# A change to a kernel

A Trainium2 kernel in raw Bass. Each change is traced through the code before it is run; then its result is given, and at the end why.

## The inputs

From the reference program:

~~~python
D_MODEL = 1024
BATCH = 1
SEQ = 1024
DEPTH = 1
ML_H = 4
ML_HD = D_MODEL // 8
ML_W = ML_H * ML_HD
ML_CONV = 4
ML_CHUNK = 64
ATT_H = 8
ATT_KV = 2
ATT_HD = 64
ATT_W = ATT_H * ATT_HD
WINDOW = 128
ATT_BLOCK = WINDOW
ROPE_THETA = 10000.0
MIX_W = ML_W + ATT_W
IN_COLS = 4 * ML_W + 2 * ML_H + ATT_W + 2 * ATT_KV * ATT_HD
D_FF = 2816
FFN_CONV = 3
N_MOD = 6
RMS_EPS = 1e-6
HEAD_DIM = 64
N_Q_HEADS = 8
N_KV_HEADS = 2
Q_PER_KV = N_Q_HEADS // N_KV_HEADS
ATTN_WIDTH = N_Q_HEADS * HEAD_DIM
KV_WIDTH = N_KV_HEADS * HEAD_DIM
ROPE_PAIRS = HEAD_DIM // 4
Q_BLOCK = 128
POOL_WINDOWS = (2, 4, 8, 16)
N_POOL_GROUPS = len(POOL_WINDOWS)
POOL_WIDTH = D_MODEL - ATTN_WIDTH
POOL_GROUP_DIM = POOL_WIDTH // N_POOL_GROUPS
MIX_WIDTH = ATTN_WIDTH + POOL_WIDTH
IN_WIDTH = ATTN_WIDTH + 2 * KV_WIDTH + POOL_WIDTH
D_FF_2 = ((8 * D_MODEL // 3 + 255) // 256) * 256
GRID_W = 64
EPS = 1e-6
_drawn_inputs = setup_inputs
def setup_inputs(seed=0):
    out = dict(first_inputs(seed))
    for name, value in second_inputs(seed + 1).items():
        if name != "x":
            out[name + "_2"] = value
    return out
def setup_inputs(seed=0):
    import zlib
    import numpy as np
    out = dict(_drawn_inputs(seed))
    spreads = {}
    factors = {'pre_mix_g': 3.751,
     'ml_conv_b': 8.0,
     'ml_i_b': 200.0,
     'ml_norm_g': 7.46,
     'attn_sinks': 8.0,
     'attn_norm_g': 4.042,
     'post_mix_g': 3.787,
     'pre_ffn_g': 2.773,
     'ffn_conv_b': 6.994,
     'post_ffn_g': 3.962,
     'norm1_g_2': 2.774,
     'q_norm_g_2': 8.0,
     'k_norm_g_2': 8.0,
     'pool_b_2': 6.442,
     'pool_scale_2': 3.127,
     'norm2_g_2': 7.709}
    for name, (base, spread) in spreads.items():
        noise = np.random.default_rng([zlib.crc32(name.encode()), seed]).standard_normal(out[name].shape)
        drawn = base * np.exp(spread * noise) if base else spread * noise
        out[name] = __import__('jax').numpy.asarray(drawn.astype(out[name].dtype))
    for name, factor in factors.items():
        out[name] = (out[name] * factor).astype(out[name].dtype)
    return out
~~~

## The kernel

This version passes the check below. Parts that the changes do not touch are left out, as marked.

~~~python
import math
from contextlib import ExitStack
import concourse.bass as bass
from concourse import mybir
F32 = mybir.dt.float32
F32R = mybir.dt.float32r
ALU = mybir.AluOpType
ACT = mybir.ActivationFunctionType
AX = mybir.AxisListType
P = 128
D = 1024
T = 1024
DK = D // P
NB = T // P
HALF = 512
FF = 2816
FT = FF // P
ML_H = 4
ML_W = ML_H * P
GATE_COL = 4 * ML_W
# ... lines 21 to 30 left out
N_FF = 3 * FT
# ... lines 32 to 48 left out
class At:
    def __init__(self, off, i=None, per=0):
        self.off, self.i, self.per = off, i, per
    def __add__(self, k):
        return At(self.off + k, self.i, self.per)
    def val(self, mul=1, add=0):
        return self.off * mul + add if self.i is None else self.i * (self.per * mul) + (self.off * mul + add)
    def half(self, mul=1, add=0):
        return At(self.off // 2, self.i, self.per // 2).val(mul, add)
# ... lines 58 to 69 left out
        self.eng, self.sem, self.n, self.box = eng, sem, start[0], start
# ... lines 71 to 74 left out
    def wait(self, back=0):
# ... lines 76 to 80 left out
def block_kernel(nc, a, out):
    ctx = ExitStack()
    with ctx:
# ... lines 84 to 86 left out
        def sem(name):
            if name not in sems:
                sems[name] = cleared.pop() if cleared else ctx.enter_context(nc.semaphore(name))
            return sems[name]
# ... lines 91 to 94 left out
                def _(pool):
                    for n in old:
                        pool.sem_clear(sems[n])
# ... lines 98 to 115 left out
        with nc.sbuf_tensor("chunk_work", [P, DK * T], F32) as chunk_work:
# ... lines 117 to 119 left out
        cbuf = sb("cbuf", [P, 4, T])
        gateF = sb("gateF", [P, DK, 64])
        FREE_KB = 71
        ATT_KB = 6
        with nc.sbuf_tensor("arena_lead", [P, (FREE_KB - 32 - ATT_KB) * 256], F32), \
             nc.sbuf_tensor("query_operand", [P, ATT_KB * 256], F32R) as att_r, \
             nc.sbuf_tensor("hid_hi", [P, 4, T], F32R) as hidhi, \
             nc.sbuf_tensor("hid_lo", [P, 4, T], F32R) as hidlo:
            pass
        arena = sb("arena", [P, FREE_KB * 256])
        def ar(kb, *shape):
            n = 1
            for s in shape:
                n *= s
            v = arena[:, kb * 256:kb * 256 + n]
            if len(shape) == 2:
                return v.rearrange("p (a b) -> p a b", b=shape[1])
            return v
# ... lines 138 to 144 stand in the diff
        up_free = sem("up_free")
        s_dve, s_pool = sem("dve_step"), sem("pool_step")
        dve_n, pool_n = [0], [0]
        n_up = [0]
        def load(sp, w, src):
# ... lines 150 to 152 left out
            if len(src.shape) == 3:
                dst = dst.rearrange("p (k c) -> p k c", k=DK)
            sp.dma_start(dst, src).then_inc(loaded[w.off % RAW], 16)
        def split_hi(act, w):
            act.wait_ge(loaded[w.off % RAW], w.half(16, 16))
            act.wait_ge(used, w.val(add=1))
            nc.scalar.activation(whi[:, w.off % RING, :], raw[:, w.off % RAW, :], ACT.Copy).then_inc(hi_done, 1)
        def split_lo(dve, w):
            dve.wait_ge(hi_done, w.val(add=1 + RAW))
            nc.vector.tensor_tensor(wlo[:, w.off % RING, :], raw[:, w.off % RAW, :],
                                    whi[:, w.off % RING, :].bitcast(F32), ALU.subtract).then_inc(lo_done, 1)
# ... lines 164 to 167 left out
        def ff_source(w, base, wg, wv, v0, wd):
            r = w.off - base
            if r < 4:
                kind, pair = r, 0
            elif r >= N_FF - 2:
                kind, pair = 4 + r - (N_FF - 2), FT - 2
            else:
                g, kind = (r - 4) // 6, (r - 4) % 6
# ... lines 176 to 207 left out
        def projection(name, base, kinds, act_evac, dve_evac, lead=None, pe_tile=None, pe_more=None, act_more=None,
# ... lines 209 to 211 left out
            def steps(eng, body):
# ... lines 213 to 219 left out
            with nc.Block(name) as block:
                @block.sync
                def _(sp):
                    if lead:
                        lead.sp(sp)
                    if sp_first:
                        sp_first(sp)
                    off, end = 4, 0
                    for c, kind in kinds:
                        end += c
                        if end > off:
                            def fetch(t, off=off):
                                load(sp, t + (base + off), tile_source(t + (base + off)))
                                if sp_tile:
                                    sp_tile(sp, t.off + off)
                            repeat(sp, end - off, 4, fetch)
                            off = end
                    for k in range(4):
                        load(sp, At(base + n + k), tile_source(At(base + n + k)))
                @block.tensor
                def _(pe):
                    def body(t, kind):
                        if lead and t.i is None and t.off < 2:
                            if t.off == 0:
                                lead.pe_pair(pe, base)
                        else:
                            pe.wait_ge(up_free, t.val(add=u0 + 1))
                            product(pe, up[t.off % 2], t + base)
                        if pe_tile:
                            pe_tile(pe, t)
                    if lead:
                        lead.pe(pe)
                    steps(pe, body)
                    if pe_more:
                        pe_more(pe)
                @block.scalar
                def _(act):
                    def body(t, kind):
                        if not (lead and t.i is None and t.off < 2):
                            split_hi(act, t + (base + AHEAD))
                        multiplied(act, t + base)
                        act_evac(act, kind, t)
                    if lead:
                        for t in range(2):
                            split_hi(act, At(t + base + AHEAD))
                        lead.act(act)
                    steps(act, body)
                    if act_more:
                        act_more(act)
                @block.vector
                def _(dve):
                    def body(t, kind):
                        if not (lead and t.i is None and t.off < 2):
                            split_lo(dve, t + (base + AHEAD))
                        dve_evac(dve, kind, t)
                    if lead:
                        for t in range(2):
                            split_lo(dve, At(t + base + AHEAD))
                        lead.dve(dve)
                    steps(dve, body)
                if pool_prog:
                    @block.gpsimd
                    def _(pool):
                        pool_prog(pool)
# ... lines 284 to 326 left out
        squares, x_sums = ar(32, DK, T), up[0][:, :]
# ... lines 328 to 344 left out
        with nc.Block("setup") as block:
# ... lines 346 to 370 left out
            def _(sp):
# ... lines 372 to 377 left out
                for name, k in PAR_ROWS:
                    if not name.startswith("pad"):
                        src = srcs[name] if name in srcs else a[name].rearrange("a (j p) -> (a j) p", p=P)
# ... lines 381 to 402 left out
                for g in range(2):
                    src = a["w_in"][0].rearrange("(k p) c -> p k c", p=P)[:, :, GATE_COL + 4 * g:GATE_COL + 4 * g + 4]
# ... lines 405 to 483 left out
        class Norm:
# ... lines 485 to 533 left out
            def dve(self, dve):
                src, y, last = self.src, self.y, self.rounds - 1
# ... lines 536 to 583 left out
        decay = col_space[:, P:P + ML_H * NB].rearrange("p (h c) -> p h c", c=NB)
        m0 = small[0:ML_H, 44:52]
        rows_dram = nc.dram_tensor("gate_rows", (ML_H, T), F32, kind="Internal").ap()
        KEY_SCALE = math.log(float(P) ** -0.5)
# ... lines 588 to 593 stand in the diff
        ROPED = (0, 2, 3, 4, 5)
        def kind_of(t):
            return "qkv" if t < 6 else "conv" if t < 14 else "v" if t < 18 else "o"
        def chunks(row):
            return row.rearrange("h (c t) -> h c t", t=P)
# ... lines 599 to 604 left out
        with nc.Block("w_in") as block:
            @block.sync
            def _(sp):
                norm_mix.sp(sp)
                sp.dma_start(cos_1, a["rope"][:, 0, :]).then_inc(tables_in, 16)
                sp.dma_start(sin_1, a["rope"][:, 1, :]).then_inc(tables_in, 16)
                for t in range(4, N_IN + 4):
                    load(sp, At(t), tile_source(At(t)))
                    for n in late_at(t - 2):
                        if n == 0:
                            sp.wait_ge(rope_step, 3 * len(ROPED))
                        if n >= 3:
                            sp.wait_ge(late_added, n - 2)
                        sp.dma_start(late_row[n % 3], ada_rows(ADA_FIRST + n // DK, n % DK))\
                          .then_inc(late_loaded[n % 3], 16)
# ... lines 620 to 662 left out
            def _(act):
                for t in range(2):
                    split_hi(act, At(t + AHEAD))
                norm_mix.act(act)
# ... lines 667 to 672 stand in the diff
                        if t >= 4:
                            act.wait_ge(spilled[t % 4], 16)
                        nc.scalar.activation(c, acc, ACT.Copy).then_inc(up_free, 1)
                        act.wait_ge(up_free, t + 3)
# ... lines 677 to 683 stand in the diff
                        nc.scalar.activation(qk[:, t - 6, :], c, ACT.Silu).then_inc(conv, 1)
                    elif kind == "v":
                        if t == 14:
                            act.wait_ge(rows_stored, 16)
                            act.wait_ge(g_pe, 1)
                        nc.scalar.activation(vt[:, t - 14, :], acc, ACT.Copy).then_inc(up_free, 1)
# ... lines 690 to 709 left out
            def _(dve):
# ... lines 711 to 754 left out
                for t in range(N_IN):
# ... lines 756 to 774 left out
                    if t == 7:
# ... lines 776 to 778 left out
                        nc.vector.tensor_copy(decay[:, :, :].rearrange("p h c -> p (h c)"),
                                              gates_out[:, P:P + ML_H * NB]).then_inc(g_dve, 1)
                    for m in late_at(t):
# ... lines 782 to 785 left out
                        elif seg >= 2:
# ... lines 787 to 791 left out
                    if t == N_IN - 1:
                        dve.wait_ge(late_done, 6 - ADA_FIRST)
                        for c, gain, seg in ((1, "post_mix_g", 2), (2, "pre_ffn_g", 4), (3, "post_ffn_g", 5)):
# ... lines 795 to 814 stand in the diff
        VA = P + 1
        work_at = [0]
# ... lines 817 to 830 left out
        qa = ar(16, 4, T)
        ka, va = ar(32, T), ar(36, T)
        kvq = ar(16, 6, T)
        rows_in = [sem(f"chunk_rows{i}") for i in range(NB // 2)]
        gate_in, kvq_in = [sem("chunk_gates0"), sem("chunk_gates1")], sem("chunk_kvq")
        c_turned, c_tokens, c_arg, c_exp, c_weights, c_values, c_gain = (
            sem("chunk_" + x) for x in ("turned", "tokens", "exponents", "exps", "weights", "values", "gains"))
        c_main, c_update, c_out = (sem("chunk_" + x) for x in ("outputs", "update", "out_turned"))
        c_state, c_zero, c_num, c_den, c_sq, c_var, c_log, c_rstd, c_scaled, c_done = (
            sem("chunk_" + x) for x in ("state", "zero", "numerators", "den", "squares", "var", "logs", "rstd", "scaled",
                                        "done"))
        with nc.Block("ml_chunks") as block:
# ... lines 843 to 845 left out
            def _(sp):
                for c in range(0, NB, 2):
                    two = slice(c * P, (c + 2) * P)
                    sp.dma_start(row_bc[:, :, two], rows_dram[:, two].partition_broadcast(P)).then_inc(rows_in[c // 2], 16)
                    if c == 0:
                        for b in range(2):
                            sp.dma_start(gate_tok[b], spill[:, 0:4, tok(b)]).then_inc(gate_in[b], 16)
                for c in range(2, NB):
# ... lines 854 to 860 stand in the diff
                def values(c):
                    pool.wait_ge(c_tokens, c + 1)
# ... lines 863 to 881 left out
            def _(act):
                def tokens(c):
                    act.wait_ge(c_turned, c + 1)
                    if c >= 2:
                        act.wait_ge(c_update, c - 1)
                        act.wait_ge(c_main, c - 1)
                    nc.scalar.activation(key_tok[c % 2], ps_k, ACT.Copy)
                    nc.scalar.activation(value_tok[c % 2][:, :, 0:P], ps_v, ACT.Copy).then_inc(c_tokens, 1)
# ... lines 890 to 901 left out
                def rstd(c):
# ... lines 903 to 972 left out
            def _(dve):
# ... lines 974 to 1040 left out
                for c in range(NB):
# ... lines 1042 to 1048 left out
                    if c + 2 < NB:
                        exponents(c + 2)
                    variance(c)
                    if c:
                        gated(c - 1)
                scale(NB - 1)
# ... lines 1055 to 1061 stand in the diff
            nkc = NB if full else 2
            wk = nkc * P
            ptile = ML_H * P
            vblocks = NB + pad // P
# ... lines 1066 to 1071 left out
            qsts = [v.rearrange("p (j s t) -> p j s t", s=2, t=P) for v in (att_r[:, 0:1024], gflat)]
# ... lines 1073 to 1081 left out
            otmp = cbuf[:, 2, 0:512]
            prob = [cbuf[:, 0, :], cbuf[:, 1, :]]
            st = sb(name + "_stats", [P, 2, 24])
# ... lines 1085 to 1091 stand in the diff
                    for g in range(2):
                        for r in range(2):
                            nc.scalar.activation(khh[64 * r:64 * r + 64, g, pad:kn], ka[64 * g:64 * g + 64, :],
                                                 ACT.Copy).then_inc(S["keys"], 1)
                def act_values(self, act):
                    for c in range(NB):
                        act.wait_ge(S["vturned"], c + 1)
                        nc.scalar.activation(vall[:, c + pad // P, :, 64:128],
                                             up[c % 2][:, 0:P].rearrange("p (g d) -> p g d", g=2),
                                             ACT.Copy).then_inc(S["vhi"], 1)
                def dve_keys(self, dve):
# ... lines 1103 to 1108 left out
                    dve.wait_ge(S["keys"], 4)
# ... lines 1110 to 1127 left out
            else:
                with nc.Block(name + "_keys") as block:
                    @block.scalar
                    def _(act):
                        keys = Keys()
                        keys.act_keys(act)
                        keys.act_values(act)
                    @block.vector
                    def _(dve):
                        keys = Keys()
                        keys.dve_keys(dve)
                        keys.dve_values(dve)
                    @block.tensor
                    def _(pe):
                        Keys().pe(pe)
            ps_t = down[0]
            ps_o = [down[1][:, 0:512], down[1][:, 512:1024] if full else down[1][:, 0:512]]
            def query_blocks(eng, ahead, body):
                ahead()
                body(At(0), True)
                with eng.Fori(0, 3) as i:
                    body(At(1, i, 2), True)
                    body(At(2, i, 2), True)
                body(At(7), False)
            def norm(n, e):
                return (n, e) if e < per_n else (n + 1, e - per_n)
            def unit(n, e):
                return At(n.off * per_n + e, n.i, n.per * per_n)
            def group(n, e):
                return At(n.off * 2 + e // units, n.i, n.per * 2)
            def ge(eng, s, at, add=0):
                if at.off + add > 0:
                    eng.wait_ge(s, at.val(add=add))
            def tokens(n):
                return bass.ds(n.val(P), P)
# ... lines 1163 to 1171 left out
            def gr_before(n, e):
                if e > 0:
                    return group(n, e - 1) if closes(e - 1) else None
                return None if n.off == 0 and n.i is None else group(n, 0) + (-1)
            def group_under(n, e):
                if not full:
                    return gr_before(n, e)
                if e < units and n.off == 0 and n.i is None:
                    return None
                return group(n, e) + (-1)
            def gr_closed(n, e):
                if not full:
                    return gr_before(n, e)
# ... lines 1185 to 1200 stand in the diff
                        act.wait_ge(S["neg_max"], u.val(add=1))
                        ge(act, S["turned"], At(2 * u.off, u.i, 2 * u.per), -2)
                        if full:
                            nc.scalar.activation(prob[sl], up[sl][:, :], ACT.Exp, scale=SC, bias=st[:, sl, 4:5],
                                                 accum_out=st[:, sl, 8:9]).then_inc(S["exp"], 1)
                        else:
                            for r in range(4):
                                nc.scalar.activation(prob[sl][:, r * wk:(r + 1) * wk], up[sl][:, r * wk:(r + 1) * wk],
                                                     ACT.Exp, scale=SC, bias=st[:, sl, 4 + r:5 + r],
                                                     accum_out=st[:, sl, 8 + r:9 + r])
# ... lines 1211 to 1222 stand in the diff
                            if e % units == 0:
                                ge(act, S["pv"], gr, -1)
                            for h in range(2):
                                act.wait_ge(S["turned"], u.val(2, h + 1))
                                nc.scalar.activation(half_of(pths[(e // units) % 2], e, h), half_src(h),
                                                     ACT.Copy).then_inc(S["p_hi"], 1)
                            if gr_closed(n, e) is not None:
                                copy_out(gr_closed(n, e))
                        if not more:
                            copy_out(group(n, per_n - 1))
                    def copy_out(gr):
                        act.wait_ge(S["pv"], gr.val(add=1))
                        ge(act, S["out"], gr)
                        nc.scalar.activation(otmp[0:64, :], ps_o[side(gr)][64:128, :], ACT.Copy).then_inc(S["out_copy"], 1)
                    query_blocks(act, ahead, body)
                @block.gpsimd
                def _(pool):
                    def band(n):
                        ge(pool, S["pv"], At(2 * n.off, n.i, 2 * n.per), -2)
                        nc.gpsimd.tensor_copy(vband[n.off % 2],
                                              lflat[:, bass.ds(n.val(384), 768)]).then_inc(S["band"], 1)
# ... lines 1244 to 1246 left out
                    def body(n, more):
                        for e in range(per_n):
                            u, sl = unit(n, e), e % 2
                            pool.wait_ge(S["recip"], u.val(add=1))
                            q = 1 if full else 4
                            p = prob[sl].rearrange("p (r k) -> p r k", k=T // q)
                            nc.gpsimd.tensor_tensor(p, p, st[:, sl, 16:16 + q].unsqueeze(2).to_broadcast([P, q, T // q]),
                                                    ALU.mult).then_inc(S["scaled"], 1)
                        if not full and more:
                            band(n + 1)
                    query_blocks(pool, ahead, body)
                @block.tensor
                def _(pe):
# ... lines 1260 to 1267 stand in the diff
                            g, h = e // 4, e
                            for hf in range(2):
                                ks = slice(hf * HALF, (hf + 1) * HALF)
# ... lines 1271 to 1273 left out
                        else:
                            mask = 0 if n.off == 0 and n.i is None else 1
                            keys = bass.ds(n.val(P), 2 * P)
# ... lines 1277 to 1288 left out
                    def turn(n, e):
                        u, sl = unit(n, e), e % 2
                        pe.wait_ge(S["scaled"], u.val(add=1))
                        for h in range(2):
                            ge(pe, S["p_lo"], At(2 * u.off + h, u.i, 2 * u.per), -1)
                            for k in range(4):
                                src = prob[sl][:, (4 * h + k) * P:(4 * h + k + 1) * P] if full else \
# ... lines 1296 to 1318 left out
                    def body(n, more):
                        for e in range(per_n):
                            if e + 2 < per_n or more:
                                scores(n, e + 2)
                            turn(n, e)
                            if group_under(n, e) is not None:
                                if full:
                                    part = e % units
                                    values(group_under(n, e), 1 - e // units, unit(n, e) + (-1),
                                           range(2 * part, 2 * part + 2))
                                else:
                                    values(gr_before(n, e), ((e - 1) // units) % 2, unit(n, e) + (-1))
                        if not more:
                            values(group(n, per_n - 1), 1, unit(n, per_n - 1))
# ... lines 1333 to 1345 stand in the diff
                        q = 1 if full else 4
                        steps = 1 if full else 3
                        mx, ng, sk = (st[:, sl, 4 * i:4 * i + q] for i in (0, 1, 3))
                        dve.wait_ge(S["scores"], u.val(add=1))
                        nc.vector.tensor_reduce(mx, up[sl].rearrange("p (r k) -> p r k", k=wk), AX.X, ALU.max)\
                          .then_inc(S["stat"], 1)
                        dve.wait_ge(S["stat"], u.val(steps, 1))
                        if not full:
                            nc.vector.tensor_tensor(mx, mx, sinks[:, 4 * e:4 * e + 4], ALU.max).then_inc(S["stat"], 1)
                            dve.wait_ge(S["stat"], u.val(steps, 2))
                            nc.vector.tensor_tensor(sk, sinks[:, 4 * e:4 * e + 4], mx, ALU.subtract)\
                              .then_inc(S["stat"], 1)
                            dve.wait_ge(S["stat"], u.val(steps, 3))
                            nc.vector.tensor_scalar(sk, sk, SC, None, ALU.mult)
                        nc.vector.tensor_scalar(ng, mx, -SC, None, ALU.mult).then_inc(S["neg_max"], 1)
                    def reciprocals(n, e):
# ... lines 1362 to 1364 left out
                        dve.wait_ge(S["exp"], u.val(add=1))
                        if not full:
                            nc.vector.tensor_tensor(su, su, sk, ALU.add).then_inc(S["sum"], 1)
                            dve.wait_ge(S["sum"], u.val(add=1))
                        nc.vector.reciprocal(rc, su).then_inc(S["recip"], 1)
                    def split_probs(n, e):
                        u = unit(n, e)
                        i = (e // units) % 2
                        for h in range(2):
                            dve.wait_ge(S["p_hi"], u.val(2, h + 1))
                            nc.vector.tensor_tensor(half_of(ptls[i], e, h), half_src(h),
                                                    half_of(pths[i], e, h).bitcast(F32), ALU.subtract)\
                              .then_inc(S["p_lo"], 1)
                    def outputs(n, gr, g):
                        dve.wait_ge(S["out_copy"], gr.val(add=1))
                        for half in range(2):
                            o_ = ps_o[side(gr)][0:64, :].rearrange("p (j s t) -> p j s t", s=2, t=P)[:, :, half, :]
                            t_ = otmp[0:64, :].rearrange("p (j s t) -> p j s t", s=2, t=P)[:, :, half, :]
                            ins = nc.vector.tensor_tensor(qa[64 * half:64 * half + 64, 2 * g:2 * g + 2, tokens(n)],
# ... lines 1384 to 1397 stand in the diff
                                maxima(n, e + 2)
                            split_probs(n, e)
                            gr = gr_closed(n, e)
                            if gr is not None and full:
                                outputs(n if e >= units else n + (-1), gr, 1 - e // units)
                            elif gr is not None:
                                outputs(n if e else n + (-1), gr, ((e - 1) // units) % 2)
                        if not more:
                            outputs(n, group(n, per_n - 1), 1)
# ... lines 1407 to 1413 stand in the diff
                self.squared, self.summed, self.log_done, self.rstd_done = (
                    sem("mix_" + x) for x in ("squares", "sums", "logs", "rstd"))
                self.product = sem("mix_products")
                self.op_hi, self.op_lo = sem("mix_hi"), sem("mix_lo")
            def tile(self, j):
                return hml[:, j, :] if j < 4 else qa[:, j - 4, :]
            def sp(self, sp):
                pass
            def act(self, act):
                def hi(j):
                    nc.scalar.activation(hhi[:, j, :], self.tile(j), ACT.Copy).then_inc(self.op_hi, 1)
                r = cbuf[:, 0, :]
                for j in range(4):
                    nc.scalar.activation(cbuf[:, j, :], self.tile(4 + j), ACT.Square).then_inc(self.squared, 1)
                hi(0)
                hi(1)
                act.wait_ge(self.summed, 4)
# ... lines 1431 to 1444 left out
            def dve(self, dve):
                def lo(j):
# ... lines 1447 to 1490 left out
        def feed_forward(name, base, y, conv_gelu, lead, x_again=None, y_squares=None):
# ... lines 1492 to 1514 left out
            with nc.Block(name) as block:
                @block.sync
                def _(sp):
                    def fetch(w):
                        load(sp, w, tile_source(w))
                    def middle(g):
                        for k in range(6):
                            fetch(tile_no(g, k))
                    def last():
                        for k in range(6):
                            w = base + N_FF - 2 + k
                            if w < N_TILES:
                                fetch(At(w))
                        if x_again:
                            sp.wait_ge(used, base + N_FF - 2 + RING)
                            sp.dma_start(x_back, x_park).then_inc(x_again, 16)
                    each_group(sp, lambda: lead.sp(sp), middle, last)
# ... lines 1532 to 1703 left out
                    def _(pool):
                        add_squares(pool, y_squares[0], y_squares[1])
# ... lines 1706 to 1713 left out
        PADT = T + 16
# ... lines 1715 to 1720 left out
        class Pooling:
# ... lines 1722 to 1728 left out
            def means(self, pool):
# ... lines 1730 to 1739 left out
                for g in range(4):
                    w, half, span = 2 << g, 1 << g, PADT
# ... lines 1742 to 1769 left out
            def act(self, act):
                for g in range(4):
                    act.wait_ge(self.product, g + 1)
                    nc.scalar.activation(pool_u[:, g, :], up[g % 2][:, :], ACT.Identity, bias=coef[:, 32 + g:33 + g],
# ... lines 1774 to 1782 stand in the diff
            with nc.Block("w_in_2") as block:
                @block.sync
                def _(sp):
                    norm1_2.sp(sp)
                    pooling.sp(sp)
                    sp.dma_start(cos_t, a["rope"][:, 2, :]).then_inc(tables, 16)
# ... lines 1789 to 1794 stand in the diff
                        pe.wait_ge(squared, n + 1)
                        if n:
                            pe.wait_ge(logs, n)
                        for hf in range(2):
                            tok = slice(hf * HALF, (hf + 1) * HALF)
                            mm = nc.tensor.matmul(down[0][:, tok], pairF[:, :], cbuf[:, 2 + n % 2, tok], start=True, stop=True)
                        mm.then_inc(summed, 1)
                    def rotate(n):
                        pe.wait_ge(normed, n + 1)
                        if n:
                            pe.wait_ge(stepped, 3 * n - 2)
# ... lines 1806 to 1808 left out
                        mm.then_inc(turned, 1)
# ... lines 1810 to 1828 left out
                    keys.pe(pe)
                @block.scalar
                def _(act):
                    def root(n):
                        r = cbuf[:, 2 + n % 2, :]
                        act.wait_ge(summed, n + 1)
# ... lines 1835 to 1846 stand in the diff
                            g = t - 2
                            nc.scalar.activation(padded[g][:, 8:8 + T], acc, ACT.Copy)
                            nc.scalar.activation(pool_u[:, g, :], acc, ACT.Copy).then_inc(up_free, 1)
                            act.wait_ge(up_free, base + t + 3)
                            act.sem_inc(pooling.given, 1)
                        else:
                            nc.scalar.activation(row_of(t), acc, ACT.Copy).then_inc(up_free, 1)
                        if t in ROPED2:
                            n = ROPED2.index(t)
                            act.wait_ge(up_free, base + t + 3)
                            if n >= 2:
                                act.wait_ge(normed, n - 1)
                            nc.scalar.activation(cbuf[:, 2 + n % 2, :], row_of(t), ACT.Square).then_inc(squared, 1)
                        if t == 2:
# ... lines 1861 to 1870 stand in the diff
                        row = row_of(ROPED2[n])
                        dve.wait_ge(roots, n + 1)
                        nc.vector.scalar_tensor_tensor(out=row, in0=row, scalar=kg if n == 0 else qg, in1=cbuf[:, 2 + n % 2, :],
                                                       op0=ALU.mult, op1=ALU.mult).then_inc(normed, 1)
                    def rope(n):
                        row = row_of(ROPED2[n])
                        if n == 0:
                            dve.wait_ge(tables, 32)
                        else:
                            dve.wait_ge(stepped, 3 * n)
                        dve.wait_ge(turned, n + 1)
                        nc.vector.tensor_tensor(cbuf[:, 0, :], down[1][:, :], sin_t, ALU.mult).then_inc(stepped, 1)
# ... lines 1883 to 1894 stand in the diff
                            rope(0)
                        if t >= 7:
                            head_norm(t - 6)
# ... lines 1898 to 1909 stand in the diff
            n_up[0] += N_IN2
        attention("attn2", True, stage=in2_stage)
        class Operands:
            def __init__(self):
                self.op_hi, self.op_lo = sem("mix2_hi"), sem("mix2_lo")
            def tile(self, j):
                return qa[:, j, :] if j < 4 else pool_u[:, j - 4, :]
# ... lines 1917 to 1922 left out
            def act(self, act):
                for j in range(DK):
                    nc.scalar.activation(hhi[:, j, :], self.tile(j), ACT.Copy).then_inc(self.op_hi, 1)
# ... lines 1926 to 1954 left out
            def _(pe):
                for b in range(NB):
                    if b >= 2:
                        pe.wait_ge(o_copy, b - 1)
                    for k in range(DK):
                        mm = nc.tensor.transpose(up[b % 2][:, k * P:(k + 1) * P], xt[:, k, b * P:(b + 1) * P], identF[:, :])
                    mm.then_inc(o_turn, 1)
            @block.scalar
            def _(act):
                for b in range(NB):
                    act.wait_ge(o_turn, b + 1)
                    nc.scalar.activation(rows[:, b, :], up[b % 2][:, :], ACT.Copy).then_inc(o_copy, 1)
            @block.sync
            def _(sp):
                for b in range(NB):
                    sp.wait_ge(o_copy, b + 1)
                    sp.dma_start(out_v[b], rows[:, b, :]).then_inc(o_out, 16)
                sp.wait_ge(o_out, 16 * NB)
# ... lines 1973 to 1976 left out
def position_tables():
# ... lines 1978 to 1984 left out
    row = ((t // 64).astype(f)[None, :] * inv[:, None]).astype(f)
# ... lines 1986 to 2008 left out
~~~

## The check

Each version is built for the chip and then run in the instruction-level simulator with its race detector on. The run must end, and the outputs must be finite and agree with the reference within bounds. A version can fail by a data race, a semaphore race, a deadlock, NaN or inf, wrong values, a read of memory that it has not written, or a refusal by the build. The simulator fills memory that was never written with NaN and refuses most reads of bytes that still belong to an earlier tile. The race detector takes semaphore waits and drains, with what follows from them, as order. Queue order serves between TensorE's matmuls and transposes, except in the row-tile case below; on another engine it does not order a compute instruction's write after an earlier compute instruction's read, whatever the distance. It also counts as data races, when nothing orders them, two engines on one PSUM bank and 32-partition quadrant, reads included; two matmuls from different row tiles of one tiling mode into one bank and quadrant; and two Pool instructions in which different Q7 cores both read or both write the same 16 partitions, the cores being counted from each operand's start partition. A wait on an engine's compute instruction covers its earlier compute instructions. Most reads of SBUF or PSUM bytes last written under another tensor's name are refused, padding included.

## Change 1, to the kernel above

~~~diff
--- before.py
+++ after.py
@@ -138,7 +138,8 @@
         ps = [ctx.enter_context(nc.psum_tensor(f"ps{i}", [P, T], F32)) for i in range(4)]
         up, down = ps[0:2], ps[2:4]
         x_park = nc.dram_tensor("x_park", (P, DK, T), F32, kind="Internal").ap()
-        spill = nc.dram_tensor("spill", (P, 10, T), F32, kind="Internal").ap()
+        spill = nc.dram_tensor("spill", (P, 6, T), F32, kind="Internal").ap()
+        q_parts = nc.dram_tensor("query_parts", (P, NB, 4, 2, P), F32, kind="Internal").ap()
         loaded = [sem("weights_loaded0"), sem("weights_loaded1")]
         hi_done, lo_done = sem("weights_hi"), sem("weights_lo")
         used = sem("tiles_multiplied")
@@ -588,6 +589,13 @@
         tap, conv, conv_step = sem("ml_tap"), sem("ml_conv"), sem("ml_conv_step")
         spilled = [sem(f"spilled{i}") for i in range(4)]
         tables_in, raw_copied, rotated, rope_step = (sem("rope1_" + x) for x in ("tables", "copied", "rotated", "steps"))
+        query_hi, query_lo = sem("query_hi"), sem("query_lo")
+        hi_stored = [sem("query_hi_stored0"), sem("query_hi_stored1")]
+        query_hi_of = [ar(16, T).bitcast(F32R), ar(20, T).bitcast(F32R)]
+        def store_query(dma, j, lo, part, sem_):
+            for b in range(2):
+                dma.dma_start(q_parts[64 * lo:64 * lo + 64, :, j, b, :],
+                              part[64 * b:64 * b + 64, :].rearrange("p (n t) -> p n t", t=P)).then_inc(sem_, 16)
         gate_sum, gate_row, rows_stored = sem("gate_sum"), sem("gate_rows"), sem("gate_rows_stored")
         g_dve, g_act, g_pe = sem("gates_vector"), sem("gates_scalar"), sem("gates_turned")
         gates_out = down[1]
@@ -667,6 +675,12 @@
                 for t in range(N_IN):
                     if t >= 2:
                         split_hi(act, At(t + AHEAD))
+                    if 4 <= t < 8:
+                        n = t - 4
+                        act.wait_ge(rope_step, 3 * n + 6)
+                        if n >= 2:
+                            act.wait_ge(hi_stored[n % 2], 32)
+                        nc.scalar.activation(query_hi_of[n % 2], cbuf[:, (t - 2) % 4, :], ACT.Copy).then_inc(query_hi, 1)
                     multiplied(act, At(t))
                     c, acc, kind = cbuf[:, t % 4, :], up[t % 2][:, :], kind_of(t)
                     if kind == "qkv":
@@ -677,7 +691,9 @@
                         act.sem_inc(raw_copied, 1)
                     elif kind == "conv":
                         if t < 10:
-                            act.wait_ge(spilled[t % 4], 32 if t >= 8 else 16)
+                            act.wait_ge(spilled[t % 4], 48 if t >= 8 else 32)
+                        elif t < 12:
+                            act.wait_ge(hi_stored[t % 2], 64)
                         nc.scalar.activation(c, acc, ACT.Identity, scale=conv_w(t - 6, 3),
                                              bias=par_col("ml_conv_b", t - 6)).then_inc(tap, 1)
                         act.wait_ge(up_free, t + 3)
@@ -795,20 +811,33 @@
                             gains(c, gain, seg)
             @block.gpsimd
             def _(pool):
-                for t, to in ((0, 8), (1, 9), (2, 4), (3, 5), (4, 6), (5, 7)):
-                    if t == 1:
+                for t in range(2):
+                    if t == 0:
+                        pool.wait_ge(rope_step, 3)
+                    else:
                         pool.wait_ge(raw_copied, 2)
-                    else:
-                        pool.wait_ge(rope_step, 3 * ROPED.index(t) + 3)
-                    pool.dma_start(spill[:, to, :], cbuf[:, t % 4, :]).then_inc(spilled[t % 4], 16)
+                    pool.dma_start(spill[:, 4 + t, :], cbuf[:, t, :]).then_inc(spilled[t], 16)
+                def query(n):
+                    t = n + 2
+                    c, hi = cbuf[:, t % 4, :], query_hi_of[n % 2]
+                    pool.wait_ge(query_hi, n + 1)
+                    nc.gpsimd.tensor_tensor(c.bitcast(F32R), c, hi.bitcast(F32), ALU.subtract).then_inc(query_lo, 1)
+                    store_query(pool, n, 0, hi.bitcast(F32), hi_stored[n % 2])
+                    pool.wait_ge(query_lo, n + 1)
+                    store_query(pool, n, 1, c, spilled[t % 4])
+                query(0)
                 pool.wait_ge(g_dve, 8)
                 pool.dma_start(rows_dram, row_a).then_inc(rows_stored, 16)
+                for n in range(1, 4):
+                    query(n)
                 for t in range(18, N_IN):
                     pool.wait_ge(up_free, t + 3)
                     pool.dma_start(spill[:, t - 18, :], cbuf[:, t % 4, :]).then_inc(spilled[t % 4], 16)
                 pool.wait_ge(rows_stored, 16)
                 for i in range(4):
-                    pool.wait_ge(spilled[i], 16 * (3 if i < 2 else 2))
+                    pool.wait_ge(spilled[i], 64 if i < 2 else 48)
+                for i in range(2):
+                    pool.wait_ge(hi_stored[i], 64)
         n_up[0] += N_IN
         def heads(v, width=P):
             return v.rearrange("p (h t) -> p h t", t=width)
@@ -854,7 +883,7 @@
                     sp.wait_ge(c_done, c - 1)
                     sp.dma_start(gate_tok[c % 2], spill[:, 0:4, tok(c)]).then_inc(gate_in[c % 2], 16)
                 sp.wait_ge(c_turned, NB)
-                sp.dma_start(kvq, spill[:, 4:10, :]).then_inc(kvq_in, 16)
+                sp.dma_start(kvq[:, 4:6, :], spill[:, 4:6, :]).then_inc(kvq_in, 16)
                 sp.wait_ge(kvq_in, 16)
             @block.gpsimd
             def _(pool):
@@ -1055,7 +1084,6 @@
                 gated(NB - 1)
         cos_t, sin_t = ar(40, T), ar(44, T)
         gflat = gateR[:, :, :, :].rearrange("p i a b -> p (i a b)")
-        qhi_odd = att_r[:, 1024:1536].rearrange("p (j t) -> p j t", t=P)
         hflat, lflat = hhi[:, :, :].rearrange("p k t -> p (k t)"), hlo[:, :, :].rearrange("p k t -> p (k t)")
         def attention(name, full, stage=None):
             pad = 0 if full else P
@@ -1085,7 +1113,7 @@
             units = 4 if full else 1
             per_n = 2 * units
             S = {x: sem(f"{name}_{x}") for x in (
-                "keys", "vturned", "vhi", "vlo", "q_hi", "q_split", "scores", "stat", "neg_max", "exp", "sum", "recip",
+                "keys", "vturned", "vhi", "vlo", "scores", "stat", "neg_max", "exp", "sum", "recip",
                 "scaled", "turned", "p_hi", "p_lo", "pv", "out_copy", "out", "band")}
             class Keys:
                 def act_keys(self, act):
@@ -1185,16 +1213,26 @@
                 return group_under(n, e) if closes(e) else None
             def side(gr):
                 return (gr.off % 2) if full else 0
+            parts = 4 if full else 1
+            q_in = [[sem(f"{name}_queries{j}_{b}") for b in range(2)] for j in range(parts)]
             with nc.Block(name) as block:
+                @block.sync
+                def _(sp):
+                    def fetch(n):
+                        q = qsts[n.off % 2].rearrange("p j s t -> p (j s t)").bitcast(F32)
+                        w = 1024 // parts
+                        src = q_parts[:, bass.ds(n.val(), 1), :, :, :].rearrange("p n j s t -> p (n j s t)")
+                        ge(sp, S["scores"], unit(n, 0), -per_n)
+                        for j in range(parts):
+                            if full and n.off == 0 and n.i is None:
+                                sp.wait_ge(q_stored[j], 64)
+                            sp.dma_start(q[:, j * w:(j + 1) * w], src[:, j * w:(j + 1) * w]).then_inc(q_in[j][n.off % 2], 16)
+                    def body(n, more):
+                        if more:
+                            fetch(n + 1)
+                    query_blocks(sp, lambda: fetch(At(0)), body)
                 @block.scalar
                 def _(act):
-                    def stage_queries(n):
-                        tok, q = tokens(n), qsts[n.off % 2]
-                        ge(act, S["scores"], unit(n, 0), -per_n)
-                        ge(act, S["q_split"], n)
-                        nc.scalar.activation(q[0:64, :, 0, :], qa[0:64, :, tok], ACT.Copy)
-                        nc.scalar.activation(q[0:64, :, 1, :], qa[64:128, :, tok], ACT.Copy)
-                        nc.scalar.activation(qhi_odd[64:128, :, :], qa[64:128, :, tok], ACT.Copy).then_inc(S["q_hi"], 1)
                     def exponentials(n, e):
                         n, e = norm(n, e)
                         u, sl = unit(n, e), e % 2
@@ -1211,12 +1249,9 @@
                             nc.scalar.activation(st[:, sl, 12:16], st[:, sl, 12:16], ACT.Exp).then_inc(S["exp"], 1)
                     def ahead():
                         nc.scalar.preload_act_table_set(EXP if full else LN_EXP)
-                        stage_queries(At(0))
                         exponentials(At(0), 0)
                     def body(n, more):
                         for e in range(per_n):
-                            if e == 0 and more:
-                                stage_queries(n + 1)
                             if e + 1 < per_n or more:
                                 exponentials(n, e + 1)
                             u, gr = unit(n, e), group(n, e)
@@ -1260,8 +1295,8 @@
                     def scores(n, e, first=False):
                         n, e = norm(n, e)
                         u = unit(n, e)
-                        if e == 0:
-                            pe.wait_ge(S["q_split"], n.val(add=1))
+                        if full and e % 2 == 0 or e == 0:
+                            pe.wait_ge(q_in[e // 2][n.off % 2], n.half(16, 16))
                         ge(pe, S["exp"], u, -1)
                         acc, q = up[e % 2], qsts[n.off % 2]
                         if full:
@@ -1333,13 +1368,6 @@
                     query_blocks(pe, ahead, body)
                 @block.vector
                 def _(dve):
-                    def split_queries(n):
-                        tok, q = tokens(n), qsts[n.off % 2]
-                        dve.wait_ge(S["q_hi"], n.val(add=1))
-                        nc.vector.tensor_tensor(q[64:128, :, 0, :], qa[0:64, :, tok], q[0:64, :, 0, :].bitcast(F32),
-                                                ALU.subtract)
-                        nc.vector.tensor_tensor(q[64:128, :, 1, :], qa[64:128, :, tok],
-                                                qhi_odd[64:128, :, :].bitcast(F32), ALU.subtract).then_inc(S["q_split"], 1)
                     def maxima(n, e):
                         n, e = norm(n, e)
                         u, sl = unit(n, e), e % 2
@@ -1384,14 +1412,11 @@
                                                           o_, t_, ALU.add)
                         ins.then_inc(S["out"], 1)
                     def ahead():
-                        split_queries(At(0))
                         maxima(At(0), 0)
                         maxima(At(0), 1)
                         reciprocals(At(0), 0)
                     def body(n, more):
                         for e in range(per_n):
-                            if e == 0 and more:
-                                split_queries(n + 1)
                             if e + 1 < per_n or more:
                                 reciprocals(*norm(n, e + 1))
                             if e + 2 < per_n or more:
@@ -1407,7 +1432,8 @@
                     query_blocks(dve, ahead, body)
         attention("attn", False)
         lasting = ("weights_loaded0", "weights_loaded1", "weights_hi", "weights_lo", "tiles_multiplied", "up_free",
-                   "dve_step", "spilled0", "spilled1", "spilled2", "spilled3", "gate_rows_stored")
+                   "dve_step", "spilled0", "spilled1", "spilled2", "spilled3", "gate_rows_stored",
+                   "query_hi_stored0", "query_hi_stored1")
         recycle("clear_mixers", lasting)
         class Mix:
             def __init__(self):
@@ -1774,9 +1800,12 @@
                                          scale=par_col("pool_scale_2", g)).then_inc(self.biased, 1)
         pooling = Pooling()
         ROPED2 = (0, 6, 7, 8, 9)
+        q_stored = [sem(f"query_stored{j}") for j in range(4)]
         def in2_stage(keys):
-            tables, squared, summed, logs, roots, normed, turned, stepped = (
-                sem("rope2_" + x) for x in ("tables", "squares", "sums", "logs", "rstd", "normed", "rotated", "steps"))
+            tables, squared, summed, logs, roots, normed, turned, stepped, q_hi, q_lo = (
+                sem("rope2_" + x) for x in ("tables", "squares", "sums", "logs", "rstd", "normed", "rotated", "steps",
+                                            "hi", "lo"))
+            hi_part = cbuf[:, 1, :]
             base = n_up[0]
             def row_of(t):
                 return kvq[:, t + 4 if t < 2 else t - 6, :]
@@ -1789,6 +1818,11 @@
                     sp.dma_start(sin_t, a["rope"][:, 3, :]).then_inc(tables, 16)
                     for t in range(4, N_IN2 + 4):
                         load(sp, At(t + T_IN2), tile_source(At(t + T_IN2)))
+                    for j in range(4):
+                        sp.wait_ge(q_hi, j + 1)
+                        store_query(sp, j, 0, hi_part, q_stored[j])
+                        sp.wait_ge(q_lo, j + 1)
+                        store_query(sp, j, 1, row_of(6 + j), q_stored[j])
                 @block.tensor
                 def _(pe):
                     def head_sums(n):
@@ -1835,12 +1869,19 @@
                         nc.scalar.activation(r, down[0][:, :], ACT.Ln, bias=eps, scale=1.0 / 64).then_inc(logs, 1)
                         act.wait_ge(logs, n + 1)
                         nc.scalar.activation(r, r, ACT.Exp, scale=-0.5).then_inc(roots, 1)
+                    def query_hi(j):
+                        act.wait_ge(stepped, 3 * j + 6)
+                        if j:
+                            act.wait_ge(q_stored[j - 1], 64)
+                        nc.scalar.activation(hi_part.bitcast(F32R), row_of(6 + j), ACT.Copy).then_inc(q_hi, 1)
                     for t in range(2):
                         split_hi(act, At(t + T_IN2 + AHEAD))
                     norm1_2.act(act)
                     for t in range(N_IN2):
                         if t >= 2:
                             split_hi(act, At(t + T_IN2 + AHEAD))
+                        if t == 9:
+                            query_hi(0)
                         multiplied(act, At(t + T_IN2))
                         acc = up[t % 2][:, :]
                         if 2 <= t < 6:
@@ -1861,10 +1902,13 @@
                             root(0)
                         if t >= 7:
                             root(t - 6)
+                    query_hi(1)
                     keys.act_keys(act)
                     root(4)
+                    query_hi(2)
                     pooling.act(act)
                     keys.act_values(act)
+                    query_hi(3)
                 @block.vector
                 def _(dve):
                     def head_norm(n):
@@ -1883,12 +1927,18 @@
                         nc.vector.tensor_tensor(row, row, cos_t, ALU.mult).then_inc(stepped, 1)
                         dve.wait_ge(stepped, 3 * n + 2)
                         nc.vector.tensor_tensor(row, row, cbuf[:, 0, :], ALU.add).then_inc(stepped, 1)
+                    def query_lo(j):
+                        row = row_of(6 + j)
+                        dve.wait_ge(q_hi, j + 1)
+                        nc.vector.tensor_tensor(row.bitcast(F32R), row, hi_part, ALU.subtract).then_inc(q_lo, 1)
                     for t in range(2):
                         split_lo(dve, At(t + T_IN2 + AHEAD))
                     norm1_2.dve(dve)
                     for t in range(N_IN2):
                         if t >= 2:
                             split_lo(dve, At(t + T_IN2 + AHEAD))
+                        if t == 9:
+                            query_lo(0)
                         if t == 2:
                             head_norm(0)
                         if t == 3:
@@ -1898,12 +1948,15 @@
                         if t >= 8:
                             rope(t - 7)
                     multiplied(dve, At(N_IN2 - 1 + T_IN2))
+                    query_lo(1)
                     rope(3)
                     dve.wait_ge(stepped, 6)
                     keys.dve_keys(dve)
                     head_norm(4)
+                    query_lo(2)
                     rope(4)
                     keys.dve_values(dve)
+                    query_lo(3)
                 @block.gpsimd
                 def _(pool):
                     pooling.means(pool)
~~~

### Trace

1. Hunks in order.
 - `spill` shrinks to 6 rows; the DRAM tensor `q_parts` (P, NB, 4, 2, P) is new.
 - w_in setup: semaphores `query_hi`, `query_lo`, `hi_stored[2]`; `query_hi_of` at arena KB 16 and 20; `store_query` (two DMAs, 32 counts).
 - w_in ScalarE: hi copy at t=4..7; spilled thresholds 32/48; `hi_stored` 64 at t=10, 11.
 - w_in Pool: stores t=0, 1; then `query(n)`: subtract in place, store hi, store lo; end waits.
 - ml_chunks: only kvq rows 4:6 are loaded.
 - attention: `qhi_odd`, `stage_queries`, `split_queries`, `q_hi`, `q_split` go; an SP block fetches into `qsts` with `q_in[j][parity]`; PE waits on `q_in`.
 - `lasting` gains two names.
 - w_in_2: `q_stored[4]`; `hi_part = cbuf[:, 1, :]`; SP stores; ScalarE `query_hi(j)`; VectorE `query_lo(j)`.

2. Spilled counts. `spilled[0]` gets 16 (t=0), 32 (query 2, t=4), 16 (t=20): 64. `spilled[1]` likewise 64. `spilled[2]` gets 32 (query 0) and 16 (t=18): 48; `spilled[3]` also 48. Evacuations: t=4, 5 wait 16; t=6, 7 wait 32; t=8, 9 wait 48. All equal the full sums at those points, and the end waits 64 and 48 agree.

3. Could ScalarE stall at t=7? Its hi copy n=3 waits `rope_step` 15 and `hi_stored[1]` 32, which comes from query(1), queued after `pool.wait_ge(g_dve, 8)`. ScalarE has already issued `split_hi` for t=7, so VectorE can enter its t=7 trip. Where the eighth `g_dve` falls relative to VectorE's evacuation work is in left-out lines. No cycle follows from printed lines.

4. Reuse of `query_hi_of[0]` at n=2. Pool in query(0) issues `tensor_tensor(c, c, hi, subtract).then_inc(query_lo, 1)`, then at once `store_query(..., hi, hi_stored[0])`, and only then waits `query_lo`. ScalarE at t=6 waits `hi_stored[0]` 32, which proves that the DMA has read hi, and then rewrites hi. Is the Pool subtract finished reading? No completion wait stands between the subtract and the hi store, and ScalarE's `spilled[2]` wait comes later in the same trip. The only link is that the DMA is issued behind the subtract on Pool. Queue order is not completion order; whether the detector lets this link count is uncertain. The suspicion stays open as possible.

5. The t=10 and t=11 waits `hi_stored[t % 2]` 64 fit two stores of 32 per slot (n=0, 2 and n=1, 3). By then the t=8 and t=9 evacuations have waited `spilled` 48, which includes the lo stores of n=2, 3, issued after Pool waited `query_lo`. That closes the subtract's read for these two.

6. Layout. `store_query` puts d of head half b at partition 64·lo+d, index (n, j, b, t). The fetch flattens (j s t), so s=b, matching the removed staging: partitions 0:64 hi, 64:128 lo. For `full`, w=256 covers one j, and `q_in[e // 2]` selects head pair e//2.

7. `q_in` counts. n=0 gives 16; At(1,i,2).half gives 16i+16; At(2,i,2) gives 16i+32; At(7) gives 64. Each parity receives four fetches, 64 in all. Fetch n waits scores ≥ per_n·(n−1), so every unit of n−2 has been multiplied before its slot is rewritten. This closes.

8. Progress in w_in_2. `query_hi(0)` at t=9 needs stepped 6, from rope(1) in VectorE's t=8 trip. `query_hi(1)` needs stepped 9 (rope(2), t=9) and `q_stored[0]` 64, for which SP must be past its weight loads; the t=9 splits precede it. `query_hi(2)` needs stepped 12 from rope(3), placed before VectorE's `dve_keys`. `query_hi(3)` needs 15 from rope(4), before `dve_values`. No printed cycle.

9. Reuse of `hi_part` inside that block: each `query_hi(j)` with j>0 waits `q_stored[j-1]` 64. That includes lo stores issued after `q_lo`, so both the DMA and VectorE are done with hi. For j=3 no later `query_hi` exists. Who waits for its store before `cbuf[:, 1, :]` is written again?

10. In attn2, `prob = [cbuf[:, 0, :], cbuf[:, 1, :]]`, so prob[1] is `hi_part`. The w_in_2 SP program ends by issuing store 3 with no wait on `q_stored[3]`. In attn2, SP's first fetch waits `q_stored[0]` 64, sends the j=0 piece (`q_in[0][0]`), then goes on to j=1..3. PE waits at e=0 for `q_in[0][0]` 16; at e=1 the condition `full and e % 2 == 0 or e == 0` is false, so no further wait. VectorE `ahead` runs maxima 0 and 1, giving `neg_max` 2. ScalarE's first body trip calls `exponentials(n, 1)`, which waits `neg_max` 2; its `turned` wait is skipped (2−2=0). It then writes `prob[1]`.

11. The chain behind that Exp reaches only `q_stored[0]`. The two DMAs reading `hi_part` for j=3 count on `q_stored[3]`, which only SP waits for, after the j=0 fetch. Could the later fetch on SP order them? The Trainium skill's DMA page says that completion is not FIFO per issuing engine, and that only the full semaphore count shows a DMA landed. A block end does not stand in for it either: attn2 itself still needs `q_stored` waits. So the Exp of unit 1 writes bytes read by a DMA whose own count that chain does not wait for. Left-out PE `ahead` lines could add a wait, but none is shown.

12. Rows of `qa` against the lo stores: outputs for rows 0, 1 need heads 0..3, thus `q_in[0]` and `q_in[1]`, thus `q_stored[0..1]`; rows 2, 3 need `q_in[3]`. Those are ordered. For attn, `q_parts` was completed by Pool's end waits on `spilled` and `hi_stored`.

13. Operand legality: the Pool subtract is in SBUF only, and all DMA sides are SBUF or DRAM with the partition in dim 0. Writing `row.bitcast(F32R)` in place keeps the same name. Nothing illegal shows.

14. Weighing: the values and counts work out. The leading fault is the unordered pair in step 11, if step 11 holds: DMA read of `cbuf[:, 1, :]` for j=3 against ScalarE's write of prob[1], present whatever the timing. Step 4's Pool read against ScalarE's rewrite would be met earlier if queue order is not counted. Both would be data races; a hang through hidden `g_dve` placement is a lesser risk. The forecast is a data race report.

Verdict before the run: it fails with a data race (chance of passing: 14 in 100).

### Result

The version failed with a data race.

~~~text
RaceCondition: Single-core race (core 0)
WRITE(arena) without proper synchronization with prior op READ(arena) which is Pool instruction #34, but this WRITE is only synchronized with Pool instructions through #30.
Prior Instruction I-2328 :  PL TensorTensor wait:S[query_hi]>=1 out=[dt.float32r@cbuf_set+2048:[[4096, 128], [1, 1024]]] in=[dt.float32@cbuf_set+2048:[[4096, 128], [1, 1024]], dt.float32@arena_set+4096:[[18176, 128], [1, 1024]]] op=AluOpType.subtract  update:S[query_lo]++1
Current Instruction I-1921 : ACT Activation wait:S[query_hi_stored0]>=32 out=[dt.float32r@arena_set+4096:[[18176, 128], [1, 1024]]] in=[dt.float32@cbuf_set:[[4096, 128], [1, 1024]], 0, 1, 0] func=ActivationFunctionType.Copy  update:S[query_hi]++1
~~~

## Trying a fix

Step 4: the message's Pool #34 is query(0)'s subtract, I-2328; I-1921 is ScalarE's t=6 copy, waiting only `query_hi_stored0` 32. Waiting `query_lo` before the hi store makes both slots' counts cover their subtract. Step 11's reader lacks a wait too, on its own count ahead of that Exp; SP now waits `q_stored[3]`.

~~~diff
--- before.py
+++ after.py
@@ -823,6 +823,6 @@
                     pool.wait_ge(query_hi, n + 1)
                     nc.gpsimd.tensor_tensor(c.bitcast(F32R), c, hi.bitcast(F32), ALU.subtract).then_inc(query_lo, 1)
+                    pool.wait_ge(query_lo, n + 1)
                     store_query(pool, n, 0, hi.bitcast(F32), hi_stored[n % 2])
-                    pool.wait_ge(query_lo, n + 1)
                     store_query(pool, n, 1, c, spilled[t % 4])
                 query(0)
@@ -1824,4 +1824,5 @@
                         sp.wait_ge(q_lo, j + 1)
                         store_query(sp, j, 1, row_of(6 + j), q_stored[j])
+                    sp.wait_ge(q_stored[3], 64)
                 @block.tensor
                 def _(pe):
~~~

Both hi DMAs are now issued after the subtract has completed, so `hi_stored` 32 orders the rewrite after both readers. The SP wait counts four DMAs of 16 that SP itself has issued, so it adds no cycle and drains `hi_part` before attn2. No count or space changes. The remaining risks are the t=7 wait behind `g_dve` 8 and left-out users of `cbuf[:, 1, :]`; a pass is more likely than not. Chance of passing: 68 in 100.

The patched version passed the check.

The run confirms the `query_hi_of` repair in the simulator; it was not run on a chip. The moved wait cures the race but gives up the overlap of subtract and hi store; By the printed lines ScalarE could wait `query_lo` for `n - 1` instead. "Step 11's reader lacks a wait too" guesses at left-out PE lines. The first run stopped earlier, so the `q_stored[3]` wait may be order that was not needed.

## Why change 1 failed

Queue order on Pool is not completion: that follows from the message and the stated check. The Trainium skill's GPSIMD reference agrees that the Q7 cores run ahead separately and the semaphore marks completion. Whether the DMAs plus ScalarE could overtake the subtract was not run. Before the change, `ge(act, S["q_split"], n)` made ScalarE wait for VectorE's subtract before it reused `qhi_odd`.

The trace in hindsight. The forecast of a data race was right. Step 4 found the exact pair but left it "possible", and step 14 put another first: "The leading fault is the unordered pair in step 11". The message settles step 4's doubt about the Pool queue link.

Step 14's "present whatever the timing" is not borne out. The first run stopped in w_in, and the patched version waits on `q_stored[3]` before attn2, so neither run shows that pair unordered. Step 11 itself conceded that left-out PE lines could hold a wait. Its sentence "The chain behind that Exp reaches only `q_stored[0]`" is false as written: ScalarE's own `query_hi(3)` in w_in_2 had waited for 64 on `q_stored[2]`. No printed wait before that Exp names `q_stored[3]`.

Step 3 rested on left-out `g_dve` lines; the pass removes that doubt in the simulator. The counts in steps 2, 5, 7 and 9 hold on recount.

To carry over. When a Pool compute instruction and a DMA issued behind it both read a buffer that another engine will rewrite, check that the rewriter is ordered after the compute instruction's completion as well as after the DMA's. A wait on that instruction's semaphore, on a later Pool compute instruction's, or on something issued after such a wait gives the first.
